# A change to a kernel

A Trainium2 kernel in Tile for eight cores. Each change is traced through the code before it is run; then its result is given, and at the end why.

## The inputs

From the reference program:

~~~python
D_MODEL = 1024
BATCH = 1
SEQ = 2048
DEPTH = 1
CHUNK = 64
Q_BLOCK = 128
SB_HEADS = 16
SB_HEAD_DIM = 64
SB_WIDTH = SB_HEADS * SB_HEAD_DIM
CV_WIDTH = D_MODEL
CV_KERNEL = 31
LN_EPS = 1e-5
DEEPNORM_ALPHA = (2.0 * DEPTH) ** 0.25
DEEPNORM_BETA = (8.0 * DEPTH) ** -0.25
SPLIT_SIZES = (SB_WIDTH, SB_WIDTH, SB_WIDTH, SB_WIDTH, CV_WIDTH, CV_WIDTH, CV_WIDTH, D_MODEL, D_MODEL)
IN_WIDTH = sum(SPLIT_SIZES)
SPLIT_POINTS = tuple(int(i) for i in np.cumsum(SPLIT_SIZES)[:-1])
kernel_name = "stickbreak_conformer_gated_hybrid"
_first_inputs = setup_float32
_narrow_inputs = setup_float32
_drawn_inputs = setup_float32
def setup_float32(seed: int = 0) -> dict:
    key = jax.random.key(0)
    ks = jax.random.split(key, 14)
    n = lambda kk, shape: jax.random.normal(kk, shape, dtype=jnp.float32)
    x = n(ks[0], (BATCH, SEQ, D_MODEL))
    ln_in_g = 1.0 + 0.02 * n(ks[1], (D_MODEL,))
    ln_in_b = 0.02 * n(ks[2], (D_MODEL,))
    w_in = n(ks[3], (DEPTH, D_MODEL, IN_WIDTH)) * D_MODEL ** -0.5
    w_sb_proj = n(ks[4], (DEPTH, SB_WIDTH, D_MODEL)) * (SB_WIDTH ** -0.5) * DEEPNORM_BETA
    conv_w = n(ks[5], (DEPTH, CV_KERNEL, CV_WIDTH)) * CV_KERNEL ** -0.5
    conv_b = 0.02 * n(ks[6], (DEPTH, CV_WIDTH))
    conv_ln_g = 1.0 + 0.02 * n(ks[7], (DEPTH, CV_WIDTH))
    conv_ln_b = 0.02 * n(ks[8], (DEPTH, CV_WIDTH))
    w_cv_proj = n(ks[9], (DEPTH, CV_WIDTH, D_MODEL)) * (CV_WIDTH ** -0.5) * DEEPNORM_BETA
    w_out = n(ks[10], (DEPTH, D_MODEL, D_MODEL)) * (D_MODEL ** -0.5) * DEEPNORM_BETA
    ln_post_g = 1.0 + 0.02 * n(ks[11], (DEPTH, D_MODEL))
    ln_post_b = 0.02 * n(ks[12], (DEPTH, D_MODEL))
    return {"x": x, "ln_in_g": ln_in_g, "ln_in_b": ln_in_b, "w_in": w_in,
            "w_sb_proj": w_sb_proj, "conv_w": conv_w, "conv_b": conv_b,
            "conv_ln_g": conv_ln_g, "conv_ln_b": conv_ln_b, "w_cv_proj": w_cv_proj,
            "w_out": w_out, "ln_post_g": ln_post_g, "ln_post_b": ln_post_b}
def setup_float32(seed=0):
    import zlib
    import numpy as np
    out = dict(_first_inputs(seed))
    spreads = {}
    factors = {'ln_in_b': 2.759,
     'conv_b': 8.0,
     'conv_ln_g': 8.0,
     'conv_ln_b': 8.0,
     'ln_post_g': 2.829,
     'ln_post_b': 2.887}
    for name, (base, spread) in spreads.items():
        noise = np.random.default_rng([zlib.crc32(name.encode()), seed]).standard_normal(out[name].shape)
        drawn = base * np.exp(spread * noise) if base else spread * noise
        out[name] = __import__('jax').numpy.asarray(drawn.astype(out[name].dtype))
    for name, factor in factors.items():
        out[name] = (out[name] * factor).astype(out[name].dtype)
    return out
def setup_float32(seed=0):
    out = dict(_narrow_inputs(seed))
    wider = {'conv_ln_g': 6.74, 'conv_ln_b': 7.01, 'ln_post_g': 3.18, 'ln_post_b': 3.18}
    for name, times in wider.items():
        mean = out[name].mean()
        out[name] = (mean + times * (out[name] - mean)).astype(out[name].dtype)
    return out
def setup_float32(seed=0):
    import zlib
    import numpy as np
    out = dict(_drawn_inputs(seed))
    spreads = {}
    factors = {}
    for name, (base, spread) in spreads.items():
        noise = np.random.default_rng([zlib.crc32(name.encode()), seed]).standard_normal(out[name].shape)
        drawn = base * np.exp(spread * noise) if base else spread * noise
        out[name] = __import__('jax').numpy.asarray(drawn.astype(out[name].dtype))
    for name, factor in factors.items():
        out[name] = (out[name] * factor).astype(out[name].dtype)
    return out
def setup_inputs():
    return {k: jnp.asarray(v).astype(jnp.bfloat16) for k, v in setup_float32(0).items()}
~~~

## The kernel

This version passes the check below.

~~~python
import concourse.bass as bass
import concourse.tile as tile
from concourse import mybir
from concourse.libnrt import ArmIdentity, PhysicalAddress, get_dma_mask_from_physical
from concourse.masks import make_identity
F32 = mybir.dt.float32
BF16 = mybir.dt.bfloat16
F16 = mybir.dt.float16
I32 = mybir.dt.int32
ACT = mybir.ActivationFunctionType
ALU = mybir.AluOpType
GROUPS = [list(range(8))]
EPS = 1e-5
ALPHA = 2.0 ** 0.25
BIG = float(2 ** 31)
CHIP_PHYS = 8
def rank0_of(arm):
    first = int(arm) - int(arm) % CHIP_PHYS
    (p,) = [p for p in range(first, first + CHIP_PHYS) if ArmIdentity(p, n=128).logical % 8 == 0]
    return p
def input_shard_spec():
    return {}
def kernel(tc, ins, outs):
    nc = tc.nc
    x = ins["x"][0]
    w_in = ins["w_in"][0]
    out = outs[0]
    out = out[0] if len(out.shape) == 3 else out
    pid = nc.sync.partition_id()
    gpid = nc.gpsimd.partition_id()
    apid = nc.scalar.partition_id()
    def ksplit(w):
        return w.rearrange("(ko ki) n -> ki ko n", ki=128)
    w_in_k = ksplit(w_in)
    with (
        tc.tile_pool(name="const", bufs=1) as cp,
        tc.tile_pool(name="persist", bufs=1) as pp,
        tc.tile_pool(name="xload", bufs=2) as xp,
        tc.tile_pool(name="small", bufs=4) as sp,
        tc.tile_pool(name="att", bufs=2) as ap,
        tc.tile_pool(name="row", bufs=1) as rp,
        tc.tile_pool(name="psA", bufs=2, space=bass.MemoryType.PSUM) as psA,
        tc.tile_pool(name="psL", bufs=2, space=bass.MemoryType.PSUM) as psL,
        tc.tile_pool(name="psX", bufs=1, space=bass.MemoryType.PSUM) as psX,
        tc.tile_pool(name="psO", bufs=1, space=bass.MemoryType.PSUM) as psO,
    ):
        nc.scalar.preload_act_table_set("natural_log_exp_and_others")
        vec_raw = cp.tile([32, 128], BF16, name="vec_raw")
        xq = []
        wslice = {}
        def load_slice(i, nm, after=None):
            w = pp.tile([128, 8, 128], BF16, name="w" + nm)
            if after is not None:
                after(w[0:1, 0, 0:1])
            nc.sync.dma_start(out=w[:], in_=w_in_k[:, :, bass.ds(i * 1024 + pid * 128, 128)])
            wslice[nm] = w
        def load_x(c, t):
            nc.sync.dma_start(out=t[:], in_=x[512 * c:512 * (c + 1), :].rearrange("(i p) d -> p i d", p=128))
        for c in range(4):
            t = xp.tile([128, 4, 1024], BF16, name="xq")
            if c == 0:
                for i in range(4):
                    nc.sync.dma_start(out=t[:, i, :], in_=x[128 * i:128 * (i + 1), :])
                    if i == 0:
                        for j, nm in enumerate(["ln_in_g", "ln_in_b", "conv_ln_g", "conv_ln_b"]):
                            nc.scalar.dma_start(out=vec_raw[8 * j:8 * (j + 1), :],
                                                in_=ins[nm][:].flatten().rearrange("(ko ki) -> ko ki", ki=128))
                for i, nm in enumerate(["q", "k", "v", "z"]):
                    load_slice(i, nm)
            elif c == 1:
                load_x(1, t)
            xq.append(t)
            if c == 0:
                xs = xp.tile([128, 2, 1024], BF16, name="xs", bufs=1)
                for hf in range(2):
                    nc.scalar.dma_start(out=xs[:, hf, :], in_=x[bass.ds(hf * 1024 + apid * 128, 128), :])
        xo1 = xp.tile([128, 1, 1024], BF16, name="xo1", bufs=1)
        wfull = {}
        def load_full(nm, src, after=None):
            w = pp.tile([128, 8, 1024], BF16, name="wf" + nm, tag="wf", bufs=2)
            if after is not None:
                after(w[0:1, 0, 0:1])
            nc.sync.dma_start(out=w[:], in_=src)
            wfull[nm] = w
        ident = cp.tile([128, 128], BF16, name="ident")
        make_identity(nc, ident[:])
        negU = cp.tile([128, 128], F16, name="negU")
        nc.gpsimd.memset(negU[:], -1.0)
        nc.gpsimd.affine_select(out=negU[:], in_=negU[:], pattern=[[-1, 128]], base=0,
                                channel_multiplier=1, compare_op=ALU.is_ge, fill=0.0)
        negO = cp.tile([128, 128], F16, name="negO")
        nc.gpsimd.memset(negO[:], -1.0)
        mask = cp.tile([128, 2, 512], BF16, name="mask")
        nc.gpsimd.memset(mask[:], BIG)
        for e in range(2):
            nc.gpsimd.affine_select(out=mask[:, e, 0:256], in_=mask[:, e, 0:256], pattern=[[1, 256]],
                                    base=-1 - e, channel_multiplier=-2, compare_op=ALU.is_ge, fill=0.0)
        zero = cp.tile([128, 512], BF16, name="zero")
        nc.vector.memset(zero[:], 0.0)
        def warm(n):
            ps = psL.tile([128, 2, 512], F32, name="L")
            for _ in range(n):
                nc.tensor.matmul(ps[:, 0, :], zero[:, 0:128], zero[:], start=True, stop=True)
        warm(24)
        ones = cp.tile([128, 128], BF16, name="ones")
        nc.gpsimd.memset(ones[:], 1.0 / 1024.0)
        epsc = cp.tile([128, 1], F32, name="epsc")
        nc.vector.memset(epsc[:], EPS)
        vec_ps = psA.tile([128, 512], BF16, name="pA")
        nc.tensor.transpose(vec_ps[:, 0:32], vec_raw[:], ident[0:32, 0:32])
        vecs = cp.tile([128, 32], F32, name="vecs")
        nc.vector.tensor_copy(vecs[:], vec_ps[:, 0:32])
        lin_g, lin_b, cln_g, cln_b = [vecs[:, 8 * i:8 * (i + 1)] for i in range(4)]
        state = {}
        def conv_taps():
            cw_raw = cp.tile([31, 128], BF16, name="cw_raw")
            nc.gpsimd.dma_start(out=cw_raw[:], in_=ins["conv_w"][0][:, bass.ds(gpid * 128, 128)])
            cb_raw = cp.tile([128, 1], BF16, name="cb_raw")
            nc.gpsimd.dma_start(out=cb_raw[:], in_=ins["conv_b"][:].flatten()[bass.ds(gpid * 128, 128)].rearrange("(p o) -> p o", o=1))
            cb = cp.tile([128, 1], F32, name="cb")
            nc.gpsimd.tensor_copy(cb[:], cb_raw[:])
            cw_rep = ap.tile([31, 4, 4, 32], BF16, name="cw_rep", tag="sgo")
            nc.gpsimd.tensor_copy(cw_rep[:].rearrange("k g j c -> k j g c"),
                                  cw_raw[:].rearrange("k (o g c) -> k o g c", o=1, c=32).to_broadcast([31, 4, 4, 32]))
            cz_ps = psA.tile([128, 512], BF16, name="pA")
            for g in range(4):
                nc.tensor.transpose(cz_ps[:, 32 * g:32 * g + 31], cw_rep[:, g, :, :].rearrange("k j c -> k (j c)"), ident[0:31, 0:31])
            cz = cp.tile([128, 4, 36], BF16, name="cz")
            nc.gpsimd.memset(cz[:], 0.0)
            for j in range(4):
                nc.vector.tensor_copy(cz[32 * j:32 * (j + 1), :, 5 - j:36 - j],
                                      cz_ps[32 * j:32 * (j + 1), 0:128].rearrange("p (g k) -> p g k", k=32)[:, :, 0:31])
            i32 = cp.tile([128, 32], BF16, name="i32")
            nc.gpsimd.tensor_tensor(out=i32[:], in0=ident[:, 0:32], in1=ident[:, 32:64], op=ALU.add)
            nc.gpsimd.tensor_tensor(out=i32[:], in0=i32[:], in1=ident[:, 64:96], op=ALU.add)
            nc.gpsimd.tensor_tensor(out=i32[:], in0=i32[:], in1=ident[:, 96:128], op=ALU.add)
            Wc = pp.tile([128, 144, 32], BF16, name="Wc", tag="diag")
            nc.gpsimd.tensor_tensor(out=Wc[:], in0=i32[:].rearrange("p (o c) -> p o c", o=1).to_broadcast([128, 144, 32]),
                                    in1=cz[:].rearrange("p g a -> p (g a)").rearrange("p (a o) -> p a o", o=1).to_broadcast([128, 144, 32]),
                                    op=ALU.mult)
            state["Wc"], state["cb"] = Wc, cb
        rowvecs = {}
        post2 = {}
        res2 = rp.tile([128, 2, 512], BF16, name="res2")
        cmat = cp.tile([128, 2, 64], F32, name="cmat")
        for j in range(2):
            nc.vector.tensor_tensor(out=cmat[:, j, :], in0=ident[:, 0:64], in1=ident[:, 64:128], op=ALU.add)
        nc.vector.tensor_scalar(out=cmat[:], in0=cmat[:], scalar1=0.5, scalar2=None, op0=ALU.mult)
        def load_rest():
            def after(dst):
                nc.vector.tensor_copy(dst, st_all[0:1, 0, 0, 0:1])
            def rowvec(nm):
                t = rp.tile([128, 1024], BF16, name=nm + "_r", tag="grow", bufs=2)
                after(t[0:1, 0:1])
                nc.sync.dma_start(out=t[:], in_=ins[nm][:].flatten().rearrange("(o d) -> o d", o=1).to_broadcast([128, 1024]))
                rowvecs[nm] = t
            after(xq[2][0:1, 0, 0:1])
            load_x(2, xq[2])
            load_slice(5, "cg", after)
            load_slice(4, "cv", after)
            after(xo1[0:1, 0, 0:1])
            nc.vector.tensor_copy(xo1[64:65, 0, 0:1], st_all[64:65, 0, 0, 0:1])
            for i in range(2):
                nc.sync.dma_start(out=xo1[64 * i:64 * (i + 1), 0, :], in_=x[bass.ds(1024 + 512 * i + pid * 64, 64), :])
            rowvec("ln_in_g")
            rowvec("ln_in_b")
            load_full("zcv", w_in_k[:, :, 6144:7168], after)
            load_x(3, xq[3])
            load_full("gsb", w_in_k[:, :, 7168:8192], after)
        def load_rest2():
            load_full("gcv", w_in_k[:, :, 8192:9216])
            load_full("cvp", ksplit(ins["w_cv_proj"][0]))
            load_full("o", ksplit(ins["w_out"][0]))
            for nm in ["ln_post_g", "ln_post_b"]:
                t = rp.tile([128, 1024], BF16, name=nm + "_r", tag="grow", bufs=2)
                nc.sync.dma_start(out=t[:], in_=ins[nm][:].flatten().rearrange("(o d) -> o d", o=1).to_broadcast([128, 1024]))
                rowvecs[nm] = t
                t = rp.tile([128, 512], BF16, name=nm + "_2")
                for j in range(2):
                    nc.sync.dma_start(out=t[64 * j:64 * (j + 1), :],
                                      in_=ins[nm][:].flatten().rearrange("(o d) -> o d", o=1)[:, 512 * j:512 * (j + 1)].to_broadcast([64, 512]))
                post2[nm] = t
        def act(out, in_, func, **kw):
            return nc.scalar.activation(out=out, in_=in_, func=func, **kw)
        def rsqrt(out, var):
            act(out, var, ACT.Ln, bias=epsc[0:var.shape[0], :])
            act(out, out, ACT.Exp, scale=-0.5)
        later = []
        def flush():
            todo = list(later)
            later.clear()
            for f in todo:
                f()
        def sigmoid(out, in_, then=None):
            e = ap.tile([128, 512], BF16, name="sg")
            act(e[:], in_, ACT.Exp, scale=-1.0)
            nc.vector.tensor_scalar(out=e[:], in0=e[:], scalar1=float(2 ** 60), scalar2=None, op0=ALU.min)
            def rest():
                l = e[:].bitcast(F16)
                act(l, e[:], ACT.Ln, bias=1.0)
                act(out, l, ACT.Exp, scale=-1.0)
                if then is not None:
                    then()
            later.append(rest)
        def order_after(inst, prev):
            if prev is not None:
                tc.add_manual_dep(inst.ins, prev.ins.name,
                                  mybir.DependencyInfo(mybir.DependencyClass.NoSync, mybir.DependencyReason.DATA),
                                  reason="one open group per bank")
        def ln_stats(src, a, n, mv):
            for i in range(n):
                st = sp.tile([128, 2, 6], F32, name="st")
                for j in range(2):
                    nc.vector.bn_stats(out=st[:, j, :], in_=src[:, a + i, 512 * j:512 * (j + 1)])
                nc.vector.bn_aggr(out=mv[:, i, :], in_=st[:])
        def ln_apply(dst, src, mean, rstd):
            return nc.vector.tensor_scalar(out=dst, in0=src, scalar1=mean, scalar2=rstd, op0=ALU.subtract, op1=ALU.mult)
        def transpose_tiles(srcs, dst, off, ks, engines, banks=None):
            n = len(srcs)
            per = 4 // n
            for k0 in range(ks.start, ks.stop, per):
                if banks and k0 in banks:
                    ps = banks[k0]
                else:
                    ps = psA.tile([128, 512], BF16, name="pA")
                for a in range(per):
                    for i in range(n):
                        nc.tensor.transpose(ps[:, 128 * (n * a + i):128 * (n * a + i + 1)], srcs[i][:, 128 * (k0 + a):128 * (k0 + a + 1)], ident[:])
                for a in range(per):
                    k = k0 + a
                    src = ps[:, 128 * n * a:128 * n * (a + 1)]
                    if engines[k % len(engines)] == "v":
                        nc.vector.tensor_scalar(out=dst[:, k, off:off + 128 * n], in0=src, scalar1=lin_g[:, k:k + 1],
                                                scalar2=lin_b[:, k:k + 1], op0=ALU.mult, op1=ALU.add)
                    else:
                        act(dst[:, k, off:off + 128 * n], src, ACT.Identity, scale=lin_g[:, k:k + 1], bias=lin_b[:, k:k + 1])
        def proj(w, rhs):
            ps = psA.tile([128, 512], F32, name="pA")
            for k in range(8):
                nc.tensor.matmul(ps[:], w[:, k, :], rhs(k), start=(k == 0), stop=(k == 7))
            return ps
        def proj_groups(lhs, rhs, n, wid):
            ps = psA.tile([128, 512], F32, name="pA")
            prev = None
            for i in range(n):
                for k in range(8):
                    m = nc.tensor.matmul(ps[:, wid * i:wid * (i + 1)], lhs(i, k), rhs(i, k), start=(k == 0), stop=(k == 7))
                    if k == 0:
                        order_after(m, prev)
                prev = m
            return ps
        xT = pp.tile([128, 8, 2048], BF16, name="xT", tag="xT")
        xoT = pp.tile([128, 8, 256], BF16, name="xoT")
        qT = pp.tile([128, 2048], BF16, name="qT")
        kT = [pp.tile([128, 2048], BF16, name="kT%d" % h) for h in range(2)]
        nc.gpsimd.memset(kT[0][64:128, :], 0.0)
        nc.gpsimd.memset(kT[1][0:64, :], 0.0)
        vE = pp.tile([128, 8, 2, 128], BF16, name="vE")
        zs = pp.tile([128, 16, 128], BF16, name="zs")
        u4 = pp.tile([128, 4, 520], BF16, name="u4", tag="uT")
        nc.gpsimd.memset(u4[:, :, 0:8], 0.0)
        def silu(out, ps, copy):
            sg = ap.tile([128, 512], BF16, name="sgo")
            sigmoid(sg[:], ps[:], lambda: nc.gpsimd.tensor_tensor(out=out, in0=out, in1=sg[:], op=ALU.mult))
            copy(out, ps[:])
        def in_q(c):
            ps = proj(wslice["q"], lambda k: xT[:, k, 512 * c:512 * (c + 1)])
            nc.scalar.copy(qT[:, 512 * c:512 * (c + 1)], ps[:])
        def in_k(c):
            ps = proj(wslice["k"], lambda k: xT[:, k, 512 * c:512 * (c + 1)])
            for h, copy in enumerate([nc.scalar.copy, nc.vector.tensor_copy]):
                copy(kT[h][64 * h:64 * (h + 1), 512 * c:512 * (c + 1)], ps[64 * h:64 * (h + 1), :])
        def in_v(c):
            t0 = 512 * c
            ps = proj_groups(lambda i, k: xT[:, k, t0 + 256 * (i // 2) + i % 2:t0 + 256 * (i // 2) + 256:2],
                             lambda i, k: wslice["v"][:, k, :], 4, 128)
            nc.scalar.copy(vE[:, 2 * c:2 * c + 2, :, :].rearrange("p a b n -> p (a b n)"), ps[:])
        def in_z(c):
            t0 = 512 * c
            ps = proj_groups(lambda i, k: xT[:, k, t0 + 128 * i:t0 + 128 * (i + 1)], lambda i, k: wslice["z"][:, k, :], 4, 128)
            silu(zs[:, 4 * c:4 * c + 4, :].rearrange("p a n -> p (a n)"), ps, nc.scalar.copy)
        mv_own = cp.tile([128, 3, 2], F32, name="mv_own")
        st_own = cp.tile([128, 2, 2], F32, name="st_own")
        st_all = cp.tile([128, 8, 2, 2], F32, name="st_all")
        rs1 = cp.tile([128, 1], F32, name="rs1")
        def stats_own():
            for i in range(2):
                ln_stats(xs, i, 1, mv_own[:, i:i + 1, :])
            nc.vector.tensor_copy(st_own[:, :, 0], mv_own[:, 0:2, 0])
            rsqrt(st_own[:, :, 1], mv_own[:, 0:2, 1])
        def stats_exchange():
            flat = st_all[:].rearrange("p r a b -> p r (a b)")
            with tc.collective(replica_groups=GROUPS, shared_outs=[flat], sems=1) as cc:
                (recv,) = cc.sems
                inc = cc.remote_dma_broadcast_einops(flat, st_own[:].rearrange("p a b -> p (a b)"), remote_sem=recv, repeat="R p f -> S p R f")
                cc.wait_inc(recv, inc, acquire=[flat])
        mv0 = cp.tile([128, 4, 2], F32, name="mv0")
        rs0 = cp.tile([128, 4], F32, name="rs0")
        def in_ln0(a):
            ln_stats(xq[0], a, 2, mv0[:, a:a + 2, :])
            rsqrt(rs0[:, a:a + 2], mv0[:, a:a + 2, 1])
            if a == 0:
                nm = cp.tile([128, 2], F32, name="nm0")
                nc.vector.scalar_tensor_tensor(out=nm[:], in0=mv0[:, 0:2, 0], scalar=-1.0, in1=rs0[:, 0:2], op0=ALU.mult, op1=ALU.mult)
                for i in range(2):
                    act(xq[0][:, i, :], xq[0][:, i, :], ACT.Identity, scale=rs0[:, i:i + 1], bias=nm[:, i:i + 1])
                return
            for i in range(a, a + 2):
                ln_apply(xq[0][:, i, :], xq[0][:, i, :], mv0[:, i, 0:1], rs0[:, i:i + 1])
        def in_ln(c, a):
            for i in range(a, a + 2):
                t = 4 * c + i
                state["ln"] = ln_apply(xq[c][:, i, :], xq[c][:, i, :], st_all[:, t % 8, t // 8, 0:1], st_all[:, t % 8, t // 8, 1:2])
        def in_tr0():
            banks = [psA.tile([128, 512], BF16, name="pA")[:] for _ in range(2)]
            for i in range(2):
                t = psL.tile([128, 2, 512], F32, name="L")
                banks += [t[:, j, :].bitcast(BF16)[:, 0:512] for j in range(2)]
            banks.append(psX.tile([128, 512], F32, name="X")[:].bitcast(BF16)[:, 0:512])
            banks.append(psO.tile([128, 4, 128], F32, name="O")[:].rearrange("p a n -> p (a n)").bitcast(BF16)[:, 0:512])
            for i in range(4):
                for k in range(8):
                    nc.tensor.transpose(banks[k][:, 128 * i:128 * (i + 1)], xq[0][:, i, 128 * k:128 * (k + 1)], ident[:])
            for k in range(8):
                if k % 2:
                    nc.vector.tensor_scalar(out=xT[:, k, 0:512], in0=banks[k], scalar1=lin_g[:, k:k + 1], scalar2=lin_b[:, k:k + 1],
                                            op0=ALU.mult, op1=ALU.add)
                else:
                    act(xT[:, k, 0:512], banks[k], ACT.Identity, scale=lin_g[:, k:k + 1], bias=lin_b[:, k:k + 1])
        def in_tr(c, k):
            transpose_tiles([xq[c][:, i, :] for i in range(4)], xT, 512 * c, range(k, k + 2), "av")
        def proj_phases(w, g):
            ps = psA.tile([128, 512], F32, name="pA")
            for k in range(8):
                for j in range(4):
                    nc.tensor.matmul(ps[32 * j:32 * (j + 1), :], w[:, k, 32 * g:32 * (g + 1)], xT[:, k, j::4],
                                     start=(k == 0), stop=(k == 7))
            return ps
        def in_cg(g):
            ps = proj_phases(wslice["cg"], g)
            sg = ap.tile([128, 512], BF16, name="sgo")
            sigmoid(sg[:], ps[:])
            state["sg%d" % g] = sg
        def in_cv(g):
            ps = proj_phases(wslice["cv"], g)
            nc.vector.tensor_tensor(out=u4[:, g, 8:520], in0=ps[:], in1=state["sg%d" % g][:], op=ALU.mult)
        res = rp.tile([128, 2, 1024], BF16, name="res")
        def rows_stats():
            ln_stats(xo1, 0, 1, mv_own[:, 2:3, :])
            later.append(lambda: (rsqrt(rs1[:], mv_own[:, 2:3, 1]), later.append(rows_apply)))
        def rows_apply():
            ln_apply(xs[:, 0, :], xs[:, 0, :], st_own[:, 0, 0:1], st_own[:, 0, 1:2])
            ln_apply(xo1[:, 0, :], xo1[:, 0, :], mv_own[:, 2, 0:1], rs1[:])
        def rows_in(k):
            src = [xs[:, 0, :], xo1[:, 0, :]]
            transpose_tiles(src, xoT, 0, range(k, k + 4), "av")
            hf = k // 4
            nc.gpsimd.tensor_tensor(out=res[:, hf, :], in0=src[hf], in1=rowvecs["ln_in_g"][:], op=ALU.mult)
            nc.gpsimd.tensor_tensor(out=res[:, hf, :], in0=res[:, hf, :], in1=rowvecs["ln_in_b"][:], op=ALU.add)
        def rows_split():
            for i in range(2):
                for j in range(2):
                    nc.sync.dma_start(out=res2[64 * j:64 * (j + 1), i, :], in_=res[64 * i:64 * (i + 1), 1, 512 * j:512 * (j + 1)])
        gg = xp.tile([128, 2, 8, 256], BF16, name="gg", tag="xq")
        yt = xp.tile([128, 1024], F32, name="yt", tag="xq")
        gates = {"zcv": rp.tile([128, 8, 256], BF16, name="gzcv"), "gsb": gg[:, 0], "gcv": gg[:, 1]}
        def gate(nm, o):
            w = wfull[nm]
            ps = proj_groups(lambda i, k: w[:, k, 128 * (o + i):128 * (o + i + 1)], lambda i, k: xoT[:, k, :], 2, 256)
            gv = gates[nm][:, o:o + 2, :].rearrange("p a n -> p (a n)")
            if nm == "zcv":
                if o == 0:
                    conv["ez"] = xp.tile([128, 8, 256], BF16, name="ez", tag="xs", bufs=1)
                ez = conv["ez"][:, o:o + 2, :].rearrange("p a n -> p (a n)")
                nc.vector.tensor_copy(gv, ps[:])
                act(ez, ps[:], ACT.Exp, scale=-1.0)
                nc.vector.tensor_scalar(out=ez, in0=ez, scalar1=BIG, scalar2=1.0, op0=ALU.min, op1=ALU.add)
            else:
                sigmoid(gv, ps[:])
        ustage = pp.tile([128, 8, 256], BF16, name="ustage")
        conv = {}
        def conv_phase(p):
            Wc, cb = state["Wc"], state["cb"]
            ps = psA.tile([128, 512], F32, name="pA")
            for m in range(9):
                for g in range(4):
                    nc.tensor.matmul(ps[32 * g:32 * (g + 1), :], Wc[:, 36 * g + 4 * m + 3 - p, :], u4[:, g, m:m + 512],
                                     start=(m == 0), stop=(m == 8))
            for col, off, wid in ((0, 0, 32), (256, 128, 16), (384, 192, 16)):
                nc.vector.tensor_scalar(out=ustage[:, :, off + p:off + 4 * wid:4],
                                        in0=ps[:, col:col + 8 * wid].rearrange("p (r i) -> p r i", r=8),
                                        scalar1=cb[:], scalar2=None, op0=ALU.add)
        def conv_exchange():
            uall = pp.tile([128, 8, 256], BF16, name="uall", tag="uT")
            conv["uall"] = uall
            with tc.collective(replica_groups=GROUPS, shared_outs=[uall[:]], sems=1) as cc:
                (recv,) = cc.sems
                inc = cc.remote_dma_broadcast_einops(uall[:], ustage[:], remote_sem=recv, rearrange="R P S F -> S P R F")
                cc.wait_inc(recv, inc, acquire=[uall[:]])
        def load_late():
            late = pp.tile([128, 2, 8, 1024], BF16, name="late", tag="xT")
            conv["oall"] = late[:, 0]
            wfull["sbp"] = late[:, 1]
            for r in range(8):
                later.append(lambda r=r: nc.gpsimd.memset(late[:, 0, r, :], 0.0))
            nc.sync.dma_start(out=wfull["sbp"], in_=ksplit(ins["w_sb_proj"][0]))
        def bcn(t, n):
            return t.rearrange("p (o n) -> p o n", o=1).to_broadcast([128, n, 256])
        def conv_ln_mean():
            uall = conv["uall"]
            mu_ps = psA.tile([128, 512], F32, name="pA")
            for k in range(8):
                nc.tensor.matmul(mu_ps[:, 0:256], ones[:], uall[:, k, :], start=(k == 0), stop=(k == 7))
            mu = rp.tile([128, 256], F32, name="mu")
            nc.vector.tensor_copy(mu[:], mu_ps[:, 0:256])
            udq = pp.tile([128, 2, 8, 256], BF16, name="udq", tag="diag")
            conv["ud"], conv["usq"], conv["mu"] = udq[:, 0, :, :], udq[:, 1, :, :], mu
        def conv_ln_sq(a):
            ud, usq = conv["ud"][:, a:a + 4, :], conv["usq"][:, a:a + 4, :]
            nc.vector.tensor_tensor(out=ud, in0=conv["uall"][:, a:a + 4, :], in1=bcn(conv["mu"][:], 4), op=ALU.subtract)
            nc.vector.tensor_tensor(out=usq, in0=ud, in1=ud, op=ALU.mult)
        def conv_ln_var():
            ud, usq = conv["ud"], conv["usq"]
            var_ps = psA.tile([128, 512], F32, name="pA")
            for k in range(8):
                nc.tensor.matmul(var_ps[:, 0:256], ones[:], usq[:, k, :], start=(k == 0), stop=(k == 7))
            cvar = rp.tile([128, 256], F32, name="cvar")
            rstd16 = rp.tile([128, 256], BF16, name="crstd16")
            act(cvar[:], var_ps[:, 0:256], ACT.Ln, bias=epsc[:])
            act(rstd16[:], cvar[:], ACT.Exp, scale=-0.5)
            conv["rstd"] = rstd16
        def conv_gate():
            conv["cT"] = pp.tile([128, 8, 256], BF16, name="cT", tag="ustage")
        def conv_gate1(a):
            d, h = conv["ud"][:, a:a + 4, :], conv["usq"][:, a:a + 4, :]
            nc.vector.tensor_tensor(out=d, in0=d, in1=bcn(conv["rstd"][:], 4), op=ALU.mult)
            for k in range(4):
                nc.vector.tensor_scalar(out=h[:, k, :], in0=d[:, k, :], scalar1=cln_g[:, a + k:a + k + 1], scalar2=cln_b[:, a + k:a + k + 1],
                                        op0=ALU.mult, op1=ALU.add)
            act(d, h, ACT.Exp, scale=-1.0)
            z = gates["zcv"][:, a:a + 4, :]
            nc.gpsimd.tensor_tensor(out=z, in0=h, in1=z, op=ALU.mult)
            def middle():
                nc.vector.tensor_scalar(out=d, in0=d, scalar1=BIG, scalar2=1.0, op0=ALU.min, op1=ALU.add)
                nc.vector.tensor_tensor(out=d, in0=d, in1=conv["ez"][:, a:a + 4, :], op=ALU.mult)
                later.append(rest)
            def rest():
                l = d.bitcast(F16)
                act(l, d, ACT.Ln)
                act(d, l, ACT.Exp, scale=-1.0)
                nc.vector.tensor_tensor(out=conv["cT"][:, a:a + 4, :], in0=z, in1=d, op=ALU.mult)
            later.append(middle)
        def conv_proj(hf, o):
            if o == 0 and hf == 0:
                conv["mcv"] = rp.tile([128, 8, 256], BF16, name="mcv", tag="gzcv")
            cT, mcv = conv["cT"], conv["mcv"]
            w = wfull["cvp"]
            cols = slice(128 * hf, 128 * (hf + 1))
            ps = proj_groups(lambda i, k: w[:, k, 128 * (o + i):128 * (o + i + 1)], lambda i, k: cT[:, k, cols], 4, 128)
            nc.vector.tensor_tensor(out=mcv[:, o:o + 4, cols], in0=ps[:].rearrange("p (a n) -> p a n", n=128),
                                    in1=gates["gcv"][:, o:o + 4, cols], op=ALU.mult)
        PIECES = [(0, 128, 0, 0, 0), (1024, 64, 128, 0, 1), (1536, 64, 192, 64, 1)]
        astage = [rp.tile([128, 8, PIECES[i][1]], BF16, name="astage%d" % i) for i in range(3)]
        piece = [{}, {}, {}]
        def exchange_a(i):
            np_ = PIECES[i][1]
            aall = rp.tile([128, 8, np_], BF16, name="aall%d" % i)
            piece[i]["aall"] = aall
            with tc.collective(replica_groups=GROUPS, shared_outs=[aall[:]], sems=1) as cc:
                (recv,) = cc.sems
                inc = cc.remote_dma_broadcast_einops(aall[:], astage[i][:], remote_sem=recv, rearrange="R P S F -> S P R F")
                cc.wait_inc(recv, inc, acquire=[aall[:]])
            if i == 2:
                for nm in ["mg", "y", "yn"]:
                    piece[i][nm] = piece[1][nm]
            else:
                piece[i]["mg"] = rp.tile([128, 8, 128], BF16, name="mg")
                piece[i]["y"] = yt
                piece[i]["yn"] = rp.tile([128, 1024], BF16, name="yn")
            piece[i]["st"] = sp.tile([128, 2, 6], F32, name="stf")
        def merge(i, o, n):
            _, wid, gc, p0, _ = PIECES[i]
            aall, mg = piece[i]["aall"], piece[i]["mg"]
            w = wfull["sbp"]
            ps = proj_groups(lambda j, k: w[:, k, 128 * (o + j):128 * (o + j + 1)], lambda j, k: aall[:, k, :], n, wid)
            t = ap.tile([128, n, wid], F32, name="mt", bufs=1)
            nc.vector.tensor_tensor(out=t[:], in0=ps[:, 0:n * wid].rearrange("p (a n) -> p a n", n=wid),
                                    in1=gates["gsb"][:, o:o + n, gc:gc + wid], op=ALU.mult)
            nc.vector.tensor_tensor(out=mg[:, o:o + n, p0:p0 + wid], in0=t[:], in1=conv["mcv"][:, o:o + n, gc:gc + wid], op=ALU.add)
        def out_proj(i, j):
            _, wid, _, p0, hf = PIECES[i]
            mg, y, st = piece[i]["mg"], piece[i]["y"], piece[i]["st"]
            ps = psA.tile([128, 512], F32, name="pA")
            rows = slice(p0, p0 + wid)
            for k in range(8):
                nc.tensor.matmul(ps[rows, :], mg[:, k, rows], wfull["o"][:, k, 512 * j:512 * (j + 1)], start=(k == 0), stop=(k == 7))
            nc.vector.scalar_tensor_tensor(out=y[rows, 512 * j:512 * (j + 1)], in0=res[rows, hf, 512 * j:512 * (j + 1)], scalar=ALPHA,
                                           in1=ps[rows, :], op0=ALU.mult, op1=ALU.add)
            nc.vector.bn_stats(out=st[rows, j, :], in_=y[rows, 512 * j:512 * (j + 1)])
        def out_proj2(i):
            _, wid, _, p0, _ = PIECES[i]
            mg = piece[i]["mg"]
            ps = psA.tile([128, 512], F32, name="pA")
            for k in range(8):
                for j in range(2):
                    nc.tensor.matmul(ps[64 * j:64 * (j + 1), :], mg[:, k, p0:p0 + 64], wfull["o"][:, k, 512 * j:512 * (j + 1)],
                                     start=(k == 0), stop=(k == 7))
            y = yt[:, 512 * (i - 1):512 * i]
            nc.vector.scalar_tensor_tensor(out=y, in0=res2[:, i - 1, :], scalar=ALPHA, in1=ps[:], op0=ALU.mult, op1=ALU.add)
            st = sp.tile([128, 6], F32, name="st2")
            nc.vector.bn_stats(out=st[:], in_=y)
            mv = sp.tile([128, 2], F32, name="mv2")
            nc.vector.bn_aggr(out=mv[:], in_=st[:])
            nc.vector.scalar_tensor_tensor(out=mv[:, 1:2], in0=mv[:, 0:1], scalar=mv[:, 0:1], in1=mv[:, 1:2], op0=ALU.mult, op1=ALU.add)
            mps = psA.tile([128, 512], F32, name="pA")
            nc.tensor.matmul(mps[:, 0:2], cmat[:].rearrange("p a b -> p (a b)"), mv[:], start=True, stop=True)
            mt = sp.tile([128, 4], F32, name="mt2")
            nc.vector.tensor_copy(mt[:, 0:2], mps[:, 0:2])
            nc.vector.scalar_tensor_tensor(out=mt[:, 2:3], in0=mt[:, 0:1], scalar=mt[:, 0:1], in1=mt[:, 1:2], op0=ALU.mult, op1=ALU.subtract)
            act(mt[:, 3:4], mt[:, 2:3], ACT.Ln, scale=-1.0, bias=epsc[:])
            act(mt[:, 3:4], mt[:, 3:4], ACT.Exp, scale=-0.5)
            piece[i]["mt"] = mt
        def gather0(oall, yn):
            with tc.collective(replica_groups=GROUPS, shared_outs=[oall], sems=1, alternate_barrier_sems=True) as cc:
                (recv,) = cc.sems
                for arm in tc.SwitchCoreId([mybir.EngineType.Pool], n=128):
                    rank = arm.logical % 8
                    dst = rank0_of(arm)
                    to = PhysicalAddress.from_phys(dst)
                    cc.remote_dma(oall[:, rank, :], yn, remote_sem=recv, pid=to.pnc, routing_id=to.rid,
                                  dma_engine_mask=get_dma_mask_from_physical(int(arm), dst))
                    if rank == 0:
                        first = int(arm) - int(arm) % CHIP_PHYS
                        inc = sum(get_dma_mask_from_physical(p, dst).bit_count() for p in range(first, first + CHIP_PHYS))
                        cc.wait_inc(recv, inc, acquire=[oall])
        def finish2(i):
            row0, wid, _, _, _ = PIECES[i]
            cl = slice(512 * (i - 1), 512 * i)
            y, yn, mt = yt[:, cl], piece[i]["yn"][:, cl], piece[i]["mt"]
            nc.vector.tensor_scalar(out=yn, in0=y, scalar1=mt[:, 0:1], scalar2=mt[:, 3:4], op0=ALU.subtract, op1=ALU.mult)
            nc.vector.tensor_tensor(out=yn, in0=yn, in1=post2["ln_post_g"][:], op=ALU.mult)
            nc.vector.tensor_tensor(out=yn, in0=yn, in1=post2["ln_post_b"][:], op=ALU.add)
            if i == 1:
                oall = pp.tile([128, 8, 512], BF16, name="oall1", tag="diag")
                nc.gpsimd.memset(oall[:], 0.0)
                oall = oall[:]
            else:
                oall = conv["oall"][:, :, cl]
            gather0(oall, yn)
            dst = out[row0:row0 + 512, :].rearrange("(r p) d -> p r d", p=64)
            for j, eng in enumerate([nc.sync, nc.scalar]):
                eng.dma_start(out=dst[:, :, 512 * j:512 * (j + 1)], in_=oall[64 * j:64 * (j + 1)])
        def finish(i):
            row0, wid, _, p0, hf = PIECES[i]
            rows = slice(p0, p0 + wid)
            y, st, yn = piece[i]["y"], piece[i]["st"], piece[i]["yn"]
            mv = sp.tile([128, 2], F32, name="mvf")
            nc.vector.bn_aggr(out=mv[rows, :], in_=st[rows])
            r = sp.tile([128, 1], F32, name="rf")
            act(r[rows, :], mv[rows, 1:2], ACT.Ln, bias=epsc[rows, :])
            act(r[rows, :], r[rows, :], ACT.Exp, scale=-0.5)
            oall = conv["oall"][rows, :, :]
            nc.vector.tensor_scalar(out=yn[:], in0=y[:], scalar1=mv[:, 0:1], scalar2=r[:], op0=ALU.subtract, op1=ALU.mult)
            nc.vector.tensor_tensor(out=yn[:], in0=yn[:], in1=rowvecs["ln_post_g"][:], op=ALU.mult)
            nc.vector.tensor_tensor(out=yn[:], in0=yn[:], in1=rowvecs["ln_post_b"][:], op=ALU.add)
            gather0(oall, yn[:])
            nc.sync.dma_start(out=out[row0:row0 + 8 * wid, :].rearrange("(r p) d -> p r d", p=wid), in_=oall)
        Sacc, Oacc = {}, {}
        def stage_qk(u):
            c, b, h = u["c"], u["b"], u["h"]
            lo, n, t0 = u["lo"], u["n"], 512 * u["c"]
            L = psL.tile([128, 2, 512], F32, name="L")
            for e in range(2):
                nc.tensor.matmul(L[:, e, 0:n], kT[h][:, 256 * b + e:256 * b + 256:2], qT[:, t0 + lo:t0 + 512], start=True, stop=True)
            u["L"] = L
        def stage_e(u):
            c, b, n, L = u["c"], u["b"], u["n"], u["L"]
            E = ap.tile([128, 2, 512], BF16, name="E", bufs=4)
            act(E[:, :, 0:n], L[:, :, 0:n], ACT.Exp, scale=0.125)
            if b >= 2 * c:
                clamp = nc.vector.tensor_tensor(out=E[:, :, 0:n], in0=E[:, :, 0:n], in1=mask[:, :, 0:n], op=ALU.min)
            else:
                clamp = nc.vector.tensor_scalar(out=E[:, :, 0:n], in0=E[:, :, 0:n], scalar1=BIG, scalar2=None, op0=ALU.min)
            order_after(clamp, state.get("ln"))
            nc.vector.scalar_tensor_tensor(out=E[:, 1, 0:n], in0=E[:, 0, 0:n], scalar=1.0, in1=E[:, 1, 0:n], op0=ALU.add, op1=ALU.mult)
            q = ap.tile([128, 512], BF16, name="q")
            nc.vector.tensor_tensor(out=q[:, 0:n], in0=E[:, 0, 0:n], in1=E[:, 1, 0:n], op=ALU.add)
            u["E"], u["q"] = E, q
        def stage_ln(u):
            n = u["n"]
            lp = ap.tile([128, 512], F16, name="lp", bufs=3)
            act(lp[:, 0:n], u["q"][:, 0:n], ACT.Ln, bias=1.0)
            u["lp"] = lp
        def stage1(u):
            c, b, h = u["c"], u["b"], u["h"]
            n, E, lp = u["n"], u["E"], u["lp"]
            S = Sacc.get(h)
            X = psX.tile([128, 512], F32, name="X")
            nc.tensor.matmul(X[:, 0:n], negU[:], lp[:, 0:n], start=True, stop=(b == 2 * c + 1))
            if b == 2 * c:
                nc.tensor.matmul(X[:, 256:512], negO[:], S[:, 256:512], start=False, stop=True)
            elif b < 2 * c:
                nc.tensor.matmul(X[:, 0:n], negO[:], S[:, 0:n], start=False, stop=True)
            C = ap.tile([128, 512], BF16, name="C")
            act(C[:, 0:n], X[:, 0:n], ACT.Exp)
            W = ap.tile([128, 2, 512], BF16, name="W")
            nc.vector.tensor_tensor(out=W[:, :, 0:n], in0=E[:, :, 0:n],
                                    in1=C[:, 0:n].rearrange("p (o n) -> p o n", o=1).to_broadcast([128, 2, n]), op=ALU.mult)
            u["W"] = W
            if b > 0:
                Sn = ap.tile([128, 512], F16, name="S%d" % h)
                if b == 2 * c + 1:
                    nc.gpsimd.tensor_copy(Sn[:, 256:512], lp[:, 0:256])
                elif b == 2 * c:
                    nc.gpsimd.tensor_copy(Sn[:, 0:256], lp[:, 0:256])
                    nc.gpsimd.tensor_tensor(out=Sn[:, 256:512], in0=lp[:, 256:512], in1=S[:, 256:512], op=ALU.add)
                else:
                    nc.gpsimd.tensor_tensor(out=Sn[:], in0=lp[:], in1=S[:], op=ALU.add)
                Sacc[h] = Sn
        def stage2(u):
            c, b, h, lo, W = u["c"], u["b"], u["h"], u["lo"], u["W"]
            if u["first"]:
                O = psO.tile([128, 4, 128], F32, name="O")
                nc.tensor.matmul(O[:].rearrange("p a n -> p (a n)"), zero[:, 0:128], zero[:], start=True, stop=False, skip_group_check=True)
                Oacc[c] = O
            O = Oacc[c]
            for s in range(lo // 128, 4):
                for e in range(2):
                    nc.tensor.matmul(O[:, s, 64 * h:64 * (h + 1)], W[:, e, 128 * s - lo:128 * (s + 1) - lo],
                                     vE[:, b, e, 64 * h:64 * (h + 1)], start=False,
                                     stop=(b == 0 and e == 1), skip_group_check=True)
            if not u["last"]:
                return
            a = ap.tile([128, 4, 128], BF16, name="a", bufs=1)
            nc.vector.tensor_tensor(out=a[:], in0=O[:], in1=zs[:, 4 * c:4 * c + 4, :], op=ALU.mult)
            ps = psA.tile([128, 512], BF16, name="pA")
            for s in range(4):
                nc.tensor.transpose(ps[:, 128 * s:128 * (s + 1)], a[:, s, :], ident[:])
            if c < 2:
                dst = astage[0][:, 4 * c:4 * c + 4, :]
            else:
                dst = astage[c - 1][:]
            nc.scalar.copy(dst.rearrange("p a n -> p (a n)"), ps[:])
            if c > 0:
                exchange_a(c - 1)
        units = []
        for c in range(4):
            for b in range(2 * c + 1, -1, -1):
                for h in range(2):
                    lo = 256 if b == 2 * c + 1 else 0
                    units.append(dict(c=c, b=b, h=h, lo=lo, n=512 - lo, first=(b == 2 * c + 1 and h == 0), last=(b == 0 and h == 1)))
        P = lambda f, *a: (lambda: f(*a))
        def stage_in(c):
            return [P(in_tr, c, k) for k in range(0, 8, 2)] + [P(in_q, c), P(in_k, c), P(in_v, c), P(in_z, c)]
        fills = [
            [P(in_v, 0), P(in_z, 0)] + stage_in(1) + [conv_taps, rows_stats, load_rest2],
            [P(in_ln, 2, 0), P(in_ln, 2, 2)] + stage_in(2) + [P(in_ln, 3, 0), P(in_ln, 3, 2)] + stage_in(3) + [P(rows_in, 0), P(rows_in, 4), rows_split],
            [f for g in range(4) for f in (P(in_cg, g), P(gate, "zcv", 2 * g), P(in_cv, g))] +
            [P(conv_phase, 0), P(gate, "gsb", 0), P(conv_phase, 1), P(gate, "gsb", 2), P(conv_phase, 2), P(conv_phase, 3), conv_exchange,
             P(gate, "gsb", 4), P(gate, "gsb", 6)],
            [load_late, P(gate, "gcv", 0), conv_ln_mean, P(conv_ln_sq, 0), P(gate, "gcv", 2), P(conv_ln_sq, 4), P(gate, "gcv", 4), conv_ln_var,
             conv_gate, P(conv_gate1, 0), P(gate, "gcv", 6), P(conv_gate1, 4), lambda: None, lambda: None] +
            [P(conv_proj, 0, 0), P(conv_proj, 0, 4)] +
            [P(merge, 0, 0, 4), P(merge, 0, 4, 4), P(out_proj, 0, 0), P(out_proj, 0, 1), P(finish, 0)] +
            [P(conv_proj, 1, 0), P(conv_proj, 1, 4), P(merge, 1, 0, 8)],
        ]
        in_ln0(0)
        in_ln0(2)
        in_tr0()
        in_q(0)
        in_k(0)
        stats_own()
        stats_exchange()
        in_ln(1, 0)
        in_ln(1, 2)
        load_rest()
        def at(i, f):
            if 0 <= i < len(units):
                f(units[i])
        def step(pos, fl):
            at(pos + 1, stage_qk)
            at(pos, stage_e)
            flush()
            at(pos - 1, stage_ln)
            for f in fl:
                f()
            at(pos - 2, stage1)
            at(pos - 3, stage2)
        stage_qk(units[0])
        pos = 0
        for c in range(4):
            nu = len([u for u in units if u["c"] == c])
            fl = fills[c]
            for i in range(nu):
                step(pos, fl[i * len(fl) // nu:(i + 1) * len(fl) // nu])
                pos += 1
        step(pos, [])
        step(pos + 1, [])
        step(pos + 2, [])
        flush()
        out_proj2(1)
        finish2(1)
        merge(2, 0, 4)
        merge(2, 4, 4)
        out_proj2(2)
        finish2(2)
~~~

## The check

Each version is built for the chip and then run in the instruction-level simulator with its race detector on. The run must end, and the outputs must be finite and agree with the reference within bounds. A version can fail by a data race, a semaphore race, a deadlock, NaN or inf, wrong values, a read of memory that it has not written, or a refusal by the build. The simulator fills memory that was never written with NaN and refuses most reads of bytes that still belong to an earlier tile. Tile gives a tile its slot at its first write; tiles of one tag take their slots in the order in which the code first writes them, while other ready work may be reordered; a deadlock over slots is found when the kernel is built. The race detector takes semaphore waits and drains, with what follows from them, as order. Queue order serves between TensorE's matmuls and transposes, except in the row-tile case below; on another engine it does not order a compute instruction's write after an earlier compute instruction's read, whatever the distance. It also counts as data races, when nothing orders them, two engines on one PSUM bank and 32-partition quadrant, reads included; two matmuls from different row tiles of one tiling mode into one bank and quadrant; and two Pool instructions in which different Q7 cores both read or both write the same 16 partitions, the cores being counted from each operand's start partition. A wait on an engine's compute instruction covers its earlier compute instructions. Most reads of SBUF or PSUM bytes last written under another tensor's name are refused, padding included.

## Change 1, to the kernel above

~~~diff
--- before.py
+++ after.py
@@ -168,9 +168,6 @@
             load_x(3, xq[3])
             load_full("gsb", w_in_k[:, :, 7168:8192], after)
         def load_rest2():
-            load_full("gcv", w_in_k[:, :, 8192:9216])
-            load_full("cvp", ksplit(ins["w_cv_proj"][0]))
-            load_full("o", ksplit(ins["w_out"][0]))
             for nm in ["ln_post_g", "ln_post_b"]:
                 t = rp.tile([128, 1024], BF16, name=nm + "_r", tag="grow", bufs=2)
                 nc.sync.dma_start(out=t[:], in_=ins[nm][:].flatten().rearrange("(o d) -> o d", o=1).to_broadcast([128, 1024]))
@@ -512,6 +509,9 @@
             mv = sp.tile([128, 2], F32, name="mv2")
             nc.vector.bn_aggr(out=mv[:], in_=st[:])
             nc.vector.scalar_tensor_tensor(out=mv[:, 1:2], in0=mv[:, 0:1], scalar=mv[:, 0:1], in1=mv[:, 1:2], op0=ALU.mult, op1=ALU.add)
+            piece[i]["mv"] = mv
+        def out_stats2(i):
+            mv = piece[i]["mv"]
             mps = psA.tile([128, 512], F32, name="pA")
             nc.tensor.matmul(mps[:, 0:2], cmat[:].rearrange("p a b -> p (a b)"), mv[:], start=True, stop=True)
             mt = sp.tile([128, 4], F32, name="mt2")
@@ -650,16 +650,18 @@
                     lo = 256 if b == 2 * c + 1 else 0
                     units.append(dict(c=c, b=b, h=h, lo=lo, n=512 - lo, first=(b == 2 * c + 1 and h == 0), last=(b == 0 and h == 1)))
         P = lambda f, *a: (lambda: f(*a))
+        load_gcv = P(load_full, "gcv", w_in_k[:, :, 8192:9216])
+        load_cvp = P(load_full, "cvp", ksplit(ins["w_cv_proj"][0]))
+        load_o = P(load_full, "o", ksplit(ins["w_out"][0]))
         def stage_in(c):
             return [P(in_tr, c, k) for k in range(0, 8, 2)] + [P(in_q, c), P(in_k, c), P(in_v, c), P(in_z, c)]
         fills = [
             [P(in_v, 0), P(in_z, 0)] + stage_in(1) + [conv_taps, rows_stats, load_rest2],
             [P(in_ln, 2, 0), P(in_ln, 2, 2)] + stage_in(2) + [P(in_ln, 3, 0), P(in_ln, 3, 2)] + stage_in(3) + [P(rows_in, 0), P(rows_in, 4), rows_split],
-            [f for g in range(4) for f in (P(in_cg, g), P(gate, "zcv", 2 * g), P(in_cv, g))] +
-            [P(conv_phase, 0), P(gate, "gsb", 0), P(conv_phase, 1), P(gate, "gsb", 2), P(conv_phase, 2), P(conv_phase, 3), conv_exchange,
-             P(gate, "gsb", 4), P(gate, "gsb", 6)],
-            [load_late, P(gate, "gcv", 0), conv_ln_mean, P(conv_ln_sq, 0), P(gate, "gcv", 2), P(conv_ln_sq, 4), P(gate, "gcv", 4), conv_ln_var,
-             conv_gate, P(conv_gate1, 0), P(gate, "gcv", 6), P(conv_gate1, 4), lambda: None, lambda: None] +
+            [P(in_cg, 0), P(in_cg, 1), P(in_cv, 0), P(in_cg, 2), P(in_cv, 1), P(in_cg, 3), P(in_cv, 2), P(in_cv, 3), load_late] +
+            [P(conv_phase, p) for p in range(4)] + [conv_exchange, P(gate, "zcv", 0), P(gate, "zcv", 2)],
+            [P(gate, "zcv", 4), P(gate, "zcv", 6), load_gcv, conv_ln_mean, P(conv_ln_sq, 0), P(gate, "gsb", 0), P(conv_ln_sq, 4), P(gate, "gsb", 2), conv_ln_var,
+             conv_gate, P(gate, "gsb", 4), P(conv_gate1, 0), P(gate, "gsb", 6), load_cvp, P(conv_gate1, 4)] + [P(gate, "gcv", o) for o in range(0, 8, 2)] + [load_o] +
             [P(conv_proj, 0, 0), P(conv_proj, 0, 4)] +
             [P(merge, 0, 0, 4), P(merge, 0, 4, 4), P(out_proj, 0, 0), P(out_proj, 0, 1), P(finish, 0)] +
             [P(conv_proj, 1, 0), P(conv_proj, 1, 4), P(merge, 1, 0, 8)],
@@ -699,8 +701,11 @@
         step(pos + 2, [])
         flush()
         out_proj2(1)
+        warm(6)
+        merge(2, 0, 4)
+        out_stats2(1)
+        merge(2, 4, 4)
         finish2(1)
-        merge(2, 0, 4)
-        merge(2, 4, 4)
         out_proj2(2)
+        out_stats2(2)
         finish2(2)
~~~

### Trace

1. The diff, hunk by hunk.
   - `load_rest2` loses the `gcv`, `cvp` and `o` loads (tag `wf`, bufs=2, SP queue). The `ln_post` rows remain (tag `grow`).
   - `out_proj2` ends at `piece[i]["mv"] = mv`. The new `out_stats2` holds the `cmat` matmul, the `mt2` tile and the Ln/Exp.
   - Three lambdas `load_gcv`, `load_cvp`, `load_o` are added.
   - `fills[2]` is now the cg/cv items, `load_late`, four `conv_phase`, `conv_exchange` and two `zcv` gates. `fills[3]` takes the other gates, the loads and the old tail (tags `wf`, `xT`, `sg`, `gzcv`, `xs`, `xq`).
   - The tail gains `warm(6)` on tag `L`, with `merge(2,..)` ahead of `finish2(1)`.

2. `wf` slots. First writes in code order are zcv, gsb, gcv, cvp, o. Does each earlier tile see its last read before its slot is asked for?
   - `fills[3]` has 30 items over 16 units, so step boundaries are 0,1,3,5,7,9,11,13,15,16,18,20,22,24,26,28,30.
   - gcv (item 2, step 1) takes zcv's slot; the last zcv gate is item 1.
   - cvp (item 13, step 7) takes gsb's slot; the last gsb gate is item 12.
   - o (item 19, step 10) takes gcv's slot; `gate gcv 6` is item 18.
   - Readers: gcv from item 15, cvp from item 20, o from item 24. No load waits on a later reader, so no cycle forms here.

3. `fills[2]`: 16 items over 12 units give boundaries 0,1,2,4,5,6,8,9,10,12,13,14,16. The steps are: 0 cg0; 1 cg1; 2 cv0, cg2; 3 cv1; 4 cg3; 5 cv2, cv3; 6 `load_late`; 7 phase 0; 8 phases 1 and 2; 9 phase 3; 10 exchange; 11 zcv0, zcv2. `in_cv` reads `state["sg%d" % g]`, which is written only when `rest` runs in a flush. Does any cv precede it?
   - sg0 is written in flush 1 and read in step 2. sg1: flush 2, read in step 3. sg2: flush 3, read in step 5.
   - sg3 is the tight one: cg3 in step 4, flush 5, cv3 in step 5. `step` calls `flush()` before the `for f in fl` loop, so the write comes first.

4. Tag `sgo` has two buffers. sg0 and sg1 are both live after flush 2. sg2 needs sg0 released: cv0 in step 2 precedes flush 3. sg3 needs sg1 released: cv1 in step 3 precedes flush 5. Two slots suffice.

5. Tag `sg` (the `e` tiles, two buffers): an `e` lives from its gate to the next flush, so three sigmoids in one step would wait on a `rest` that comes later.
   - cg items fall one per step.
   - gsb0 is in step 3, gsb2 in step 4, gsb4 in step 5, gsb6 in step 6.
   - gcv0 is in step 8, and its `rest` runs in flush 9. Step 9 then holds gcv2 and gcv4, two tiles. Flush 10 drains both before gcv6.
   The maximum is two; no third write is asked for.

6. The two `lambda: None` entries are gone. Do `cT` and `mcv` still follow the gate chain?
   - `conv_gate1(4)` is item 14, step 7. `middle` runs in flush 8 and appends `rest`, which runs in flush 9 because `flush` copies the list first. That writes `cT[:, 4:8]` and last reads `z`.
   - `conv_gate1(0)` is item 11, step 6, finished in flush 8.
   - `conv_proj(0,0)` is item 20, step 11. It reads `cT` and writes `mcv` into the `gzcv` slot, two steps after the last read of `z`.
   - It also reads `gates["gcv"][:, 0:4]`, from flushes 9 and 10. `conv_proj(0,4)` in step 11 reads columns from gcv6, whose `rest` runs in flush 11, before the fills.

7. Conv data order. `conv_gate1(0)` needs `z` and `ez` channels 0–3, from zcv0 and zcv2 in step 11 of c=2. Channels 4–7 come from steps 0 and 1 of c=3. `conv["ez"]` is made at `o == 0`, the first zcv gate. Its slot was `xs`, last read in `rows_in(0)` of `fills[1]`. Mean is item 3, squares 4 and 6, variance 8, `conv_gate` 9, gates 11 and 14: each producer precedes its reader. `udq` takes `diag` after phase 3's last `Wc` read.

8. `load_late` now runs in c=2. `late` shares tag `xT`, one buffer. Does anything read `xT` after step 6? The readers are `in_tr`/`in_q`/`in_k`/`in_v`/`in_z` in earlier fills and `proj_phases` through cv3 in step 5. The `conv_phase` calls read `u4`, and `gate` reads `xoT`. The first write, the `sbp` DMA, waits only on finished matmuls. The eight Pool memsets run in flush 7, well before `gather0` in `finish(0)` (item 26, step 14), so unsent rows hold zeros.

9. SP queue. `ln_post_g` and `ln_post_b` need `grow` slots freed by `rows_in` in `fills[1]`. `rows_in` needs `xs`, `xo1` and the `ln_in` rows, all loaded earlier, and `xq[3]` is issued in `load_rest`, earlier too. `rows_split` follows `rows_in`. Nothing behind the wait feeds it.

10. Tag `xq`: `gg` is first written in flush 4 of c=3 (gsb0's `rest`), `yt` in step 13 (`out_proj(0,0)`, item 24). That keeps the code order, after xq[2] and xq[3] were last read in `in_tr`. `merge(0,..)` in step 12 reads gsb gates finished in flush 7.

11. Tail. `warm(6)` writes an `L` tile from the constant `zero`; earlier `L` tiles are read by `stage_e`, so a slot is free, and nobody reads the result. `merge(2,..)` uses `piece[2]["aall"]`, created by `exchange_a(2)` in `step(pos + 2)`, and writes `mg` columns 64:128, while `out_proj2(1)` reads columns 0:64. `out_stats2(1)` reads `piece[1]["mv"]`, one of four `mv2` slots with two used. `finish2(1)` finds `piece[1]["mt"]` set, and `out_stats2(2)` precedes `finish2(2)`. psA tiles are each consumed by VectorE at once. The Trainium skill calls two engines on one PSUM bank and quadrant a collision; the warm matmuls sit in their own `L` bank, and Tile orders reuse of its slot.

12. Collective order stays exchange_a(0), conv_exchange, exchange_a(1), finish(0)'s gather, exchange_a(2), then the last two gathers, the same on each core. No tile grows.

13. Weighing: no step leaves a fault. The riskiest new access is `in_cv(3)` reading sg3 one step after its gate, closed by `flush()` standing ahead of the fill loop. Next is the pair of `e` tiles in step 9, exactly filling two slots. The forecast is a pass.

Verdict before the run: it passes the check (chance of passing: 88 in 100).

### Result

The version passed the check.

## Why change 1 passed

A near version read memory that it had not written, or went out of bounds:

~~~text
concourse.bass_interp.WorkerFailure: Worker process crashed during simulation: 1 (exit code 1), 2 (exit code 1), 3 (exit code 1), 4 (exit code 1), 5 (exit code 1), 6 (exit code 1), 7 (exit code 1), 8 (exit code 1)
Worker 1 raised RuntimeError: Attempt to read data for sbuf tensor sgo_1422 (id: 161) accessed memory that's potentially conflicting with
- sgo_1164 (line 260, id: 135)
(The other workers' errors are in this exception's `r
~~~

From that version to this one:

~~~diff
--- before.py
+++ after.py
@@ -659,5 +659,5 @@
             [P(in_v, 0), P(in_z, 0)] + stage_in(1) + [conv_taps, rows_stats, load_rest2],
             [P(in_ln, 2, 0), P(in_ln, 2, 2)] + stage_in(2) + [P(in_ln, 3, 0), P(in_ln, 3, 2)] + stage_in(3) + [P(rows_in, 0), P(rows_in, 4), rows_split],
-            [f for g in range(4) for f in (P(in_cg, g), P(in_cv, g))] + [load_late] +
+            [P(in_cg, 0), P(in_cg, 1), P(in_cv, 0), P(in_cg, 2), P(in_cv, 1), P(in_cg, 3), P(in_cv, 2), P(in_cv, 3), load_late] +
             [P(conv_phase, p) for p in range(4)] + [conv_exchange, P(gate, "zcv", 0), P(gate, "zcv", 2)],
             [P(gate, "zcv", 4), P(gate, "zcv", 6), load_gcv, conv_ln_mean, P(conv_ln_sq, 0), P(gate, "gsb", 0), P(conv_ln_sq, 4), P(gate, "gsb", 2), conv_ln_var,
~~~

The easiest place to break was the order of `in_cg` and `in_cv` in `fills[2]`. `in_cg(g)` creates the `sgo` tile, but the tile's only write, `act(out, l, ACT.Exp, scale=-1.0)`, sits in `rest`, which `later.append(rest)` defers to the next `flush()`. `step` calls `flush()` before `for f in fl`, so `in_cv(g)` must fall in a later step than `in_cg(g)`.

The passing list does that. Sixteen items over 12 units put cg0 in step 0, cg1 in step 1, cv0 and cg2 in step 2, cv1 in step 3, cg3 in step 4, cv2 and cv3 in step 5.

The near version has the same 16 items as pairs `P(in_cg, g), P(in_cv, g)`. Step 2 then takes items 2 and 3, cg1 with cv1, and step 5 takes items 6 and 7, cg3 with cv3. There `in_cv` reads `state["sg%d" % g][:]` before its `rest` has run. The message, a read of `sgo_1422` over bytes of `sgo_1164`, both of tag `sgo`, fits this. Which of the two pairs it names is not stated; sg1, the first, is likely. The deciding rule is the code's deferral; the refusal of the read is the message's.

On a chip. No chip run of this version is shown, and a pass in the simulator leaves that open.

The trace in hindsight. The forecast was right. Step 3 decided it: it asked whether any cv precedes its deferred write, counted all 16 items over 12 steps correctly, and closed on `flush()` standing before the fill loop. That is the very line the near version's order defeats.

Two steps are false in a detail and a third is incomplete. Step 7 says "last read in `rows_in(0)`" of the `xs` slot. `rows_in(4)` reads it later, since `src` holds both `xs` and `xo1` and `transpose_tiles` transposes both in each call. Both calls are in `fills[1]`, before the first `ez` write, so the finding stands. Step 8 counts `in_tr` among the readers of `xT`, but `in_tr` reads `xq` and writes `xT`; it too runs only in earlier fills, so that finding stands as well. Step 12 leaves out `stats_exchange`, which comes before the collectives it lists and which the change does not touch.

The run settles the doubts over the `wf`, `sg` and `xT` slots for the build and the simulator.

To carry over. When a change regroups work items around a deferred write, run the integer split of items into steps and check that each reader falls in a later step than its producer, after the flush that issues the write.
